# A change to a kernel

A Trainium2 kernel in raw Bass. Each change is traced through the code before it is run; then its result is given, and at the end why.

## The inputs

From the reference program:

~~~python
D_MODEL = 1024
BATCH = 1
SEQ = 512
DEPTH = 2
PLE_DIM = 256
N_EVEN = (DEPTH + 1) // 2
N_ODD = DEPTH // 2
A_WIDTH = D_MODEL // 2
A_GROUPS = 4
A_GROUP_DIM = A_WIDTH // A_GROUPS
A_CHUNK = 128
B_HEADS = 4
B_HEAD_DIM = (D_MODEL // 2) // B_HEADS
B_WIDTH = B_HEADS * B_HEAD_DIM
B_CONV = 4
B_CHUNK = 64
C_HEADS = 8
C_HEAD_DIM = D_MODEL // (2 * C_HEADS)
C_VALUE_DIM = 2 * C_HEAD_DIM
Q_BLOCK = 128
D_FF = 4 * D_MODEL
EVEN_IN = 2 * A_WIDTH + 4 * B_WIDTH + 2 * B_HEADS
NORM_EPS = 1e-6
RES_SCALE = 0.5
N_MIXERS = 2
N_GLA = (DEPTH + 1) // 2
N_NSA = DEPTH // 2
ROPE_THETA = 10000.0
NEG = -1e30
BIG = 1e9
GLA_HEADS = 4
GLA_DK = D_MODEL // 2 // GLA_HEADS
GLA_DV = D_MODEL // GLA_HEADS
GLA_QK = GLA_HEADS * GLA_DK
GLA_V = GLA_HEADS * GLA_DV
GLA_GATE_RANK = 16
GLA_GATE_NORMALIZER = 16.0
GLA_CHUNK = 64
GLA_IN = 2 * GLA_QK + GLA_V + GLA_GATE_RANK + GLA_V
NSA_HEADS = 16
NSA_GROUPS = 4
NSA_HPG = NSA_HEADS // NSA_GROUPS
NSA_DH = D_MODEL // NSA_HEADS
CMP_BLOCK = 32
def setup_inputs(seed=0):
    out = dict(first_inputs(seed))
    for name, value in second_inputs(seed + 1).items():
        if name != "x":
            out[name + "_2"] = value
    return out
def setup_inputs(seed=0):
    import zlib
    import numpy as np
    out = dict(_drawn_inputs(seed))
    spreads = {}
    factors = {'ln_ple': 3.231,
     'gla_b_gk_2': 8.0,
     'nsa_b_gate_2': 8.0,
     'nsa_pe_k_2': 52.506,
     'nsa_pe_v_2': 6.289}
    for name, (base, spread) in spreads.items():
        noise = np.random.default_rng([zlib.crc32(name.encode()), seed]).standard_normal(out[name].shape)
        drawn = base * np.exp(spread * noise) if base else spread * noise
        out[name] = __import__('jax').numpy.asarray(drawn.astype(out[name].dtype))
    for name, factor in factors.items():
        out[name] = (out[name] * factor).astype(out[name].dtype)
    return out
~~~

## The kernel

This version passes the check below. Parts that the changes do not touch are left out, as marked.

~~~python
import math
from contextlib import ExitStack
import numpy as np
import concourse.bass as bass
from concourse import mybir
F32 = mybir.dt.float32
I32 = mybir.dt.int32
U32 = mybir.dt.uint32
FR = mybir.dt.float32r
BF = mybir.dt.bfloat16
ALU = mybir.AluOpType
ACT = mybir.ActivationFunctionType
AX = mybir.AxisListType
NEG = -1.0e30
EPS = 1e-6
# ... lines 16 to 22 stand in the diff
N_CM, N_CN, N_BD, N_IR, N_INV, N_N2 = 0, 128, 256, 260, 264, 266
def constants():
    p = np.arange(128)
    j, i = p[:, None], p[None, :]
    c = np.zeros((128, C_N), np.float32)
# ... lines 28 to 32 left out
    g = np.zeros((128, G_N), np.float32)
    g[:, G_US:G_US + 128] = j < i
    for k in range(6):
        w = 2 ** k
        m = (j // (2 * w) == i // (2 * w)) & (j // w % 2 == 1) & (i // w % 2 == 0)
# ... lines 38 to 43 stand in the diff
    l = np.zeros((128, L_N), np.float32)
    l[:, L_M:L_M + 128] = (j <= i) & (j // 64 == i // 64)
    l[:, L_R:L_R + 512] = np.arange(512)[None, :] % 64 != 0
    n = np.zeros((128, N_N), np.float32)
    n2 = np.zeros((128, N_N2), np.float32)
    n[:, N_NM:N_NM + 512] = np.where(x <= j, 0, NEG)
    def rot(src):
        m = np.zeros((128, 128), np.float32)
# ... lines 52 to 59 left out
    for par in range(2):
        a = np.zeros((128, 128), np.float32)
# ... lines 62 to 76 left out
def weight_plan(I):
# ... lines 78 to 80 left out
    def F(w, c0, c1):
        plan.extend(("F", rows(w)[:, 0:8, c:c + 256]) for c in range(c0, c1, 256))
# ... lines 83 to 86 left out
    def mlp(i):
        def up(q):
            F(I["w_mlp1"][i], 1024 * q, 1024 * q + 1024)
# ... lines 90 to 99 left out
    w = I["w_in_e"][0]
    S(w, 3072, 3080)
# ... lines 102 to 109 stand in the diff
    ple(0)
    w = I["w_qkv_o"][0]
    for c in (0, 256):
        F(w, c, c + 256)
        F(w, 1024 + c, 1024 + c + 256)
    T(w, 2048, 3072)
    for c in (512, 768):
        F(w, c, c + 256)
        F(w, 1024 + c, 1024 + c + 256)
# ... lines 119 to 123 left out
    F(w, 0, 1024)
    T(w, 1024, 2048)
    F(w, 2064, 3088)
# ... lines 127 to 138 left out
class Tally:
    def wait_ge(self, *a, **k):
        return self
    then_inc = matmul = transpose = activation = copy = preload_act_table_set = dma_start = wait_ge
# ... lines 143 to 146 left out
        self.do, self.name, self.seen, self.made, self.table = do, name, {}, 0, "ln_exp"
    def wait_ge(self, sem, n):
        if sem is not None and self.seen.get(sem.name, 0) < n:
            self.seen[sem.name] = n
            self.do.wait_ge(sem, n)
# ... lines 152 to 162 left out
    def up(self, name, *event, by=1):
        self.n[name] = self.n.get(name, 0) + by
        if event:
            self.put(event, name, self.n[name])
        return self.sem(name), by
# ... lines 168 to 170 left out
    def at(self, *event):
        if not self.known:
            return None, 0
        name, n = self.value[event]
        return self.sem(name), n
# ... lines 176 to 179 left out
class Banks:
# ... lines 181 to 185 left out
    def take(self, *job, keep=False, bank=None):
# ... lines 187 to 197 left out
    def drop(self, *job):
        self.kept.discard(self.where[job][0])
    def empty(self, *job):
        b, n = self.where[job]
        return self.book.sem(f"bank{b}_read"), n - 1
    def filled(self, *job):
        return self.book.sem(f"bank{self.where[job][0]}_full"), 1
    def full(self, *job):
        b, n = self.where.get(job, (0, 1))
        return self.book.sem(f"bank{b}_full"), n
    def read(self, *job):
        return self.book.sem(f"bank{self.where[job][0]}_read"), 1
    def free(self, *job):
        b, n = self.where.get(job, (0, 1))
        return self.book.sem(f"bank{b}_read"), n
EVEN, MLP0, PLE0, ODD, MLP1, PLE1, GLA, NSA = range(8)
# ... lines 214 to 269 left out
    before = None
# ... lines 271 to 274 left out
        before = kind, pair
# ... lines 276 to 280 left out
def bass_decoder_pair(nc, I, K, out):
    with ExitStack() as ctx:
# ... lines 283 to 285 left out
        ps = Banks(book)
        up, at, now = book.up, book.at, book.now
        H = sb("H", [128, 4, 1024])
        XH = sb("XH", [128, 8, 512], FR)
        XL = sb("XL", [128, 8, 512], FR)
        NR, NS_ = 2, 3
        RAW = sb("RAW", [128, NR, 2048])
        WH = sb("WH", [128, NS_, 1024], FR)
        WL = sb("WL", [128, NS_, 1024], FR)
        with nc.sbuf_tensor("HP", [128, 2, 2, 8, 512], FR) as HP:
            pass
        with nc.sbuf_tensor("PP0", [128, 20480], F32):
            with nc.sbuf_tensor("PP", [128, 2, 2, 512], FR) as PP:
                pass
        AR = sb("AR", [128, 12, 2048])
        CS = sb("CS", [128, 1152])
        XN = sb("XN", [128, 2, 1024])
        TM = sb("TM", [128, 4, 512])
        CB = sb("CB", [128, C_N])
        COL = sb("COL", [128, 158])
        ST = sb("ST", [128, 304])
        PSUM = ctx.enter_context(nc.psum_tensor("PSUM", [128, 8, 512], F32))
        PS = [PSUM[:, i, :] for i in range(8)]
        IDT = CB[:, C_ID:C_ID + 128]
        ONE = CB[:, C_ONE:C_ONE + 128]
        UTR = CB[:, C_U:C_U + 128]
        EPSC = CB[:, C_EPS:C_EPS + 1]
        LNQC = CB[:, C_LNQ:C_LNQ + 1]
# ... lines 314 to 317 left out
        def slot(i, n=1):
            return AR[:, i:i + n, :].rearrange("p a b -> p (a b)")
# ... lines 320 to 322 left out
        def b1(ap, n):
            return ap.unsqueeze(1).broadcast_to([ap.shape[0], n, ap.shape[1]])
        def b2(ap, n):
            return ap.unsqueeze(2).broadcast_to([ap.shape[0], ap.shape[1], n])
        def quad(ap):
            return ap.rearrange("p (h t) -> p h t", h=4)
        turn = turns()
        tm_at = {name: i for i, (name, _) in enumerate(turn)}
        def tm(*name):
            return TM[:, tm_at[name] % 4, :]
        def tm_clear(*name):
            if tm_at[name] < 4:
                return None, 0
            kind, *job = turn[tm_at[name] - 4][1]
            if kind == "full":
                return ps.full(*job)
            if kind == "free":
                return ps.free(*job)
            return at(kind, *job)
        def bank(*job):
            return PS[ps.where[job][0]]
        def tt(x, o, a, b, op):
            return x.do.tensor_tensor(o, a, b, op)
        def ts(x, o, a, s1, s2, op0, op1=None):
            if op1 is None:
                return x.do.tensor_scalar(o, a, s1, None, op0)
            return x.do.tensor_scalar(o, a, s1, s2, op0, op1)
        def stt(x, o, a, s, b, op0, op1):
            return x.do.scalar_tensor_tensor(out=o, in0=a, scalar=s, in1=b, op0=op0, op1=op1)
        def act(a, o, i, func, **kw):
            if func in (ACT.Ln, ACT.Exp):
                if a.table != "ln_exp":
                    a.do.preload_act_table_set("natural_log_exp_and_others")
                a.table = "ln_exp"
            elif func not in (ACT.Square, ACT.Copy, ACT.Abs, ACT.Relu):
                a.table = func
            return a.do.activation(o, i, func, **kw)
        def step(x, instruction):
            instruction.then_inc(*up(x.name + "_step"))
            x.wait_ge(*now(x.name + "_step"))
# ... lines 363 to 369 left out
        first_part = {}
# ... lines 371 to 374 left out
        def part_views(j):
# ... lines 376 to 386 left out
            hi = WH[:, j % NS_, 0:k * c].rearrange("p (k n) -> p k n", k=k)
# ... lines 388 to 394 left out
        def act_weights(a, upto):
            while a.made <= upto and a.made < len(parts):
                j = a.made
                r, hi, _ = part_views(j)
                a.wait_ge(*at("raw", parts[j][0]))
                if j >= NS_:
                    a.wait_ge(*at("used", j - NS_))
                a.do.copy(hi, r).then_inc(*up("w_hi", "w_hi", j))
                a.made += 1
        def dve_weights(v, upto):
            while v.made <= upto and v.made < len(parts):
                j = v.made
                r, hi, lo = part_views(j)
                v.wait_ge(*at("w_hi", j))
                tt(v, lo, r, hi.bitcast(F32), ALU.subtract).then_inc(*up("w_lo", "w", j))
                u, i, n = parts[j]
                if i == n - 1:
                    book.same(("raw_split", u), ("w", j))
                v.made += 1
        def part(p, kind):
# ... lines 415 to 417 left out
            _, hi, lo = part_views(j)
# ... lines 419 to 430 left out
        def several(p, job, items, bank=None):
# ... lines 432 to 436 left out
        def turned(p, job, items, bank=None):
# ... lines 438 to 444 left out
        def feat_slowly(p, job, n, bank, count, before=0):
            for t in range(4):
                p.wait_ge(*at("xl", n, t, 1))
            j, hi, lo = part(p, "F")
# ... lines 449 to 463 left out
        def feat(p, job, n, kind="F", keep=False):
            for t in range(4):
                p.wait_ge(*at("xl", n, t, 1))
            j, hi, lo = part(p, kind)
# ... lines 468 to 493 left out
        def toks(p, tag, ready, n_parts=4, kind="T", xs=None, tail=False, head=False, mid=(), after=None,
# ... lines 495 to 529 left out
        def normed(n):
            def ready(p, j, t):
                p.wait_ge(*at("xl", n, t, 1))
            return ready
# ... lines 534 to 604 left out
        def rest_of_x(x, n, t, h):
            x.wait_ge(*at("x_hi", n, t, h))
            hi = XH[:, 4 * h:4 * h + 4, 128 * t:128 * t + 128]
# ... lines 608 to 641 left out
        def pe_mlp(p, l):
# ... lines 643 to 649 left out
            def down(q, c):
                last = q == 3
                toks(p, ("down", l, q, c), hid_ready(l, q), xs=(HP[:, q % 2, 0], HP[:, q % 2, 1]), tail=last and c == 1,
                     after=(lambda t: pe_ready(p, n + 1, t)) if last and c else None)
# ... lines 654 to 699 left out
        def dve_mlp(v, l):
            n = (MLP0, MLP1)[l]
            def up_(q):
                for m in range(8):
# ... lines 704 to 708 left out
                    hi = HP[:, q % 2, 0, m, :]
# ... lines 710 to 726 left out
            for k in range(2):
                v.wait_ge(*at("p_hi", l, k))
                hi = PP[:, 0, k, :]
# ... lines 730 to 741 left out
        def pe_ple(p, l):
# ... lines 743 to 747 left out
            def after(t):
# ... lines 749 to 754 left out
        def act_ple(a, l):
            n = (PLE0, PLE1)[l]
            for c in range(2):
                for t in (1, 3):
                    a.wait_ge(*ps.full("pv", l, c, t))
                    a.do.copy(PV[:, t, 512 * c:512 * c + 512], bank("pv", l, c, t)[:, :]).then_inc(*ps.read("pv", l, c, t))
                act_weights(a, first_part["pv", l, c] + 3)
            for c in range(2):
                j = first_part["pg", l, c]
                act_weights(a, j + (5 if c == 0 else 3))
                for t in range(4):
                    g = GTE[:, t, 512 * c:512 * c + 512]
                    a.wait_ge(*ps.full("pg", l, c, t))
                    act(a, g, bank("pg", l, c, t)[:, :], ACT.Exp, scale=-1.0).then_inc(*ps.read("pg", l, c, t))
                    a.wait_ge(*ps.free("pg", l, c, t))
                    step(a, act(a, g, g, ACT.Ln, bias=ONEC))
                    act(a, g, g, ACT.Exp, scale=-1.0).then_inc(*up("ple_gate", "ple_gate", l, c, t))
# ... lines 772 to 807 left out
                    dve_half(v, n + 1, 3)
                    dve_weights(v, j + 6)
# ... lines 810 to 815 stand in the diff
        def nv(i):
            return slot(i).rearrange("p (n h t) -> p n h t", n=4, h=4)
        GR, BR, KB, QN, KN, VT = hv(0), hv(1), hv(2), hv(3), hv(4), hv(5)
        QKV = (QN, KN, VT)
        QKV_LATER = [(j, m) for j in range(3) for m in range(4)][2:]
        EZ = slot(6).rearrange("p (m t) -> p m t", m=4)
        UT = slot(7).rearrange("p (m t) -> p m t", m=4)
# ... lines 823 to 828 left out
        mu, va = slot(9)[:, 1536:1552], slot(9)[:, 1552:1568]
        VB, KD, AT, QK, Y = nv(9), nv(10), nv(11), nv(1), nv(0)
        XY = slot(8).rearrange("p (n s h t) -> p n s h t", n=4, s=2, h=4)
        M = slot(5)[:, 0:1024].rearrange("p (n h t) -> p n h t", n=4, h=4)
# ... lines 833 to 839 stand in the diff
        def heads_of(b, l, r):
# ... lines 841 to 844 left out
        def pe_gate(p, g):
            p.wait_ge(*at("vn"))
            p.wait_ge(*ps.free("ws"))
            several(p, ("gate", g), lambda b: [
                (b[:, 128 * n:128 * n + 128], VG[:, n, 128 * g:128 * g + 128], WT[:, g, :]) for n in range(4)])
        def pe_l2(p, j, ms):
            for m in ms:
                p.wait_ge(*at("sq", j, m))
                several(p, ("l2", j, m), lambda b: [(b[:, :], ONE, tm("sq", j, m))])
        def pe_token_form(p, name, n, src):
            turned(p, (name, n), lambda b: [(b[:, 128 * h:128 * h + 128], src[:, h, n, :]) for h in range(4)])
        def pe_products(p, n):
# ... lines 857 to 859 left out
            several(p, ("qk", n), lambda b: heads_of(b, lambda h: KN[:, h, n, :], lambda h: QN[:, h, n, :]))
        def pe_even(p):
# ... lines 862 to 865 left out
            feats_first(p, [("es",), ("qkv", 0, 0), ("qkv", 0, 1)], EVEN, "SFF",
                        [lambda: pe_turn(p, EVEN, 2), lambda: pe_turn(p, EVEN, 3), rows_turned])
            p.wait_ge(*ps.free("es"))
            turned(p, ("few_t", "e"), lambda b: [
                (b[:, 8 * t:8 * t + 8], tm("few", "e")[0:8, 128 * t:128 * t + 128]) for t in range(4)])
            def decay_sums():
                p.wait_ge(*at("g"))
                several(p, ("gc",), lambda b: [(b[:, 0:16], UTR, gg)])
            def after(t):
                if t == 0:
                    pe_row(p, "g", 2)
                elif t == 1:
# ... lines 878 to 884 stand in the diff
                if i < 3:
                    pe_row(p, "b", 1 + i)
# ... lines 887 to 910 stand in the diff
                for _ in range(n):
                    next(pieces)
            beside(3)
            for n in range(4):
# ... lines 915 to 928 stand in the diff
                    p.wait_ge(*ps.free("m", lv, n))
                    several(p, ("xy", lv, n), lambda b: [
# ... lines 931 to 937 stand in the diff
                several(p, ("m", 6, n), lambda b: [(b[l, 64 * h:64 * h + 64], AT[u, n, h, l], XY[u, n, 0, h, :])
                                                   for h in range(4)])
            for n in range(4):
                p.wait_ge(*ps.free("m", 6, n))
# ... lines 942 to 954 stand in the diff
                        p.wait_ge(*at("w", w))
                        m = chain(p, bank(*job)[:, :], three(lambda k: (XH[:, 2 * i + k, cs], XL[:, 2 * i + k, cs]),
# ... lines 957 to 963 stand in the diff
                            m.then_inc(*up("w_used", "used", w))
                    yield
            products = [x for c in range(2) for x in [gm(c)] * 4]
            def gm_product():
                next(products.pop(0))
            def head_norm(n):
# ... lines 970 to 975 stand in the diff
                    p.wait_ge(*at("kg"))
                    several(p, ("ks", n), lambda b: heads_of(b, lambda h: KB[:, h, n, :], lambda h: SS[:, h, :]))
                    gm_product()
                    p.wait_ge(*ps.free("ks", n))
                p.wait_ge(*at("y_zero"))
                p.wait_ge(*at("y_diagonal", n))
# ... lines 982 to 1006 stand in the diff
            for c in range(2):
                toks(p, ("eo", c), heads_ready, 2, xs=(XH[:, 4:8, :], XL[:, 4:8, :]), tail=True,
                     after=(lambda t: pe_ready(p, MLP0, t)) if c else None)
        def act_row(a, w, n):
            a.wait_ge(*ps.full("row", w, n))
            a.do.copy((GR if w == "g" else BR)[:, :, n, :], quad(bank("row", w, n)[:, :])).then_inc(*ps.read("row", w, n))
        def act_squares(a, j, ms):
            for m in ms:
                a.wait_ge(*at("qkv", j, m))
                a.wait_ge(*tm_clear("sq", j, m))
                act(a, tm("sq", j, m), QKV[j][:, m, :, :].rearrange("p n t -> p (n t)"), ACT.Square).then_inc(
                    *up("sq", "sq", j, m))
        def act_l2(a, j, ms):
            for m in ms:
                x = tm("sq", j, m)
                a.wait_ge(*ps.full("l2", j, m))
                act(a, x, bank("l2", j, m)[:, :], ACT.Ln, bias=EPSC).then_inc(*ps.read("l2", j, m))
                a.wait_ge(*ps.free("l2", j, m))
                bias = {"bias": LNQC} if j == 0 else {}
# ... lines 1026 to 1032 stand in the diff
            a.wait_ge(*ps.full("few_t", "e"))
            pv = bank("few_t", "e")[:, 0:32].rearrange("p (n a h) -> p n a h", n=4, a=2)
            act(a, v4(beta), pv[:, :, 0, :], ACT.Sigmoid).then_inc(*up("beta", "beta"))
            a.wait_ge(*ps.free("few_t", "e"))
            step(a, act(a, e1, gy, ACT.Abs))
            step(a, act(a, e1, e1, ACT.Exp, scale=-1.0))
            act(a, e1, e1, ACT.Ln, bias=ONEC).then_inc(*up("soft", "soft"))
            a.wait_ge(*at("a_log"))
            act(a, ST[:, 12:16], ST[:, 12:16], ACT.Exp).then_inc(*up("soft", "a_exp"))
            def conv(j, m):
# ... lines 1043 to 1045 left out
                act(a, y, bank("qkv", j, m)[:, :], ACT.Copy, scale=col(R_CV + 36 + 4 * j + m)).then_inc(
# ... lines 1047 to 1058 left out
            for t in range(4):
                a.wait_ge(*ps.full("ev", t))
                act(a, VG[:, t, :], bank("ev", t)[:, :], ACT.Gelu_apprx_tanh).then_inc(*ps.read("ev", t))
                if t == 0:
                    act_row(a, "g", 2)
                elif t == 1:
                    act_row(a, "g", 3)
                    a.wait_ge(*at("ec_diff"))
                    act(a, ec, ec, ACT.Exp).then_inc(*up("ec", "ec"))
                    act(a, v4(gr), GR[:, :, :, 127].rearrange("p h n -> p n h"), ACT.Exp).then_inc(*up("ec", "gl"))
                elif t == 3:
                    act_row(a, "b", 0)
            act_weights(a, j + 6)
            def z_gate(m):
                a.wait_ge(*ps.full("ez", m))
                act(a, EZ[:, m, :], bank("ez", m)[:, :], ACT.Silu).then_inc(*ps.read("ez", m))
                act_weights(a, first_part["ez", m] + 3)
            def gate(m):
                a.wait_ge(*ps.full("eu", m))
                a.wait_ge(*tm_clear("gu", m))
                act(a, tm("gu", m), bank("eu", m)[:, :], ACT.Gelu_apprx_tanh).then_inc(*ps.read("eu", m))
                act_weights(a, first_part["eu", m] + 3)
            for i, (j, m) in enumerate(QKV_LATER):
# ... lines 1082 to 1159 stand in the diff
                    if c:
                        act_ready(a, MLP0, t, j + 1)
# ... lines 1162 to 1164 left out
        def dve_row(v, w, n):
            v.wait_ge(*at("g"))
            v.wait_ge(*at("beta"))
            v.wait_ge(*tm_clear("row", w, n))
            src, base = (gg, UTR) if w == "g" else (beta, IDT)
            tt(v, quad(tm("row", w, n)), b1(base, 4), b2(v4(src)[:, n, :], 128), ALU.mult).then_inc(*up("row", "row", w, n))
        def dve_gate(v, g):
            v.wait_ge(*ps.full("gate", g))
            v.wait_ge(*at("bs"))
            stt(v, quad(UT[:, g, :]), quad(bank("gate", g)[:, :]), col(R_VG + g), b1(BS[:, 128 * g:128 * g + 128], 4),
                ALU.mult, ALU.add).then_inc(*ps.read("gate", g))
        def dve_l2(v, j, ms):
            for m in ms:
                x = QKV[j][:, m, :, :].rearrange("p n t -> p (n t)")
                v.wait_ge(*at("l2_scale", j, m))
                tt(v, x, x, tm("sq", j, m), ALU.mult).then_inc(*up("l2", "l2", j, m))
        def dve_token_form(v, name, n, dst, sc):
            v.wait_ge(*ps.full(name, n))
            v.wait_ge(*ps.free("gate", 3))
            v.wait_ge(*at("ec"))
# ... lines 1185 to 1223 stand in the diff
            pv = bank("few_t", "e")[:, 0:32].rearrange("p (n a h) -> p n a h", n=4, a=2)
            tt(v, v4(gy), pv[:, :, 1, :], b1(ST[:, 8:12], 4), ALU.add).then_inc(*ps.read("few_t", "e"))
# ... lines 1226 to 1228 left out
            stt(v, v4(gg), v4(gy), -1.0, b1(ST[:, 12:16], 4), ALU.mult, ALU.mult).then_inc(*up("g", "g"))
# ... lines 1230 to 1245 left out
            v.wait_ge(*ps.full("gc"))
            v.do.tensor_copy(gc, bank("gc")[:, 0:16]).then_inc(*ps.read("gc"))
# ... lines 1248 to 1254 left out
            v.wait_ge(*ps.free("gc"))
            tt(v, v4(ec), GR[:, :, :, 127].rearrange("p h n -> p n h"), v4(gc), ALU.subtract).then_inc(
# ... lines 1257 to 1260 left out
            def gate(m):
                v.wait_ge(*ps.free("eu", m))
                v.wait_ge(*ps.free("gate", m))
                tt(v, UT[:, m, :], UT[:, m, :], tm("gu", m), ALU.mult).then_inc(*up("ut", "ut", m))
                dve_weights(v, first_part["eu", m] + 3)
            for i, (j, m) in enumerate(QKV_LATER):
# ... lines 1267 to 1269 left out
                if i == 0:
                    v.wait_ge(*ps.free("ev", 3))
                    step(v, v.do.tensor_reduce(mu, vg, AX.X, ALU.add))
                    ts(v, mu, mu, 1.0 / 128, None, ALU.mult).then_inc(*up("v_mean", "v_mean"))
                elif i == 2:
# ... lines 1275 to 1308 stand in the diff
                    m = tt(v, M[:, n, :, :], bank("m", lv, n)[:, 0:256].rearrange("p (h t) -> p h t", h=4),
                           b1(LM[lv], 4), ALU.mult)
                    m.then_inc(*ps.read("m", lv, n))
                if lv <= 4:
                    dve_token_form(v, "kd", lv - 1, KD, ec)
                for n in range(4):
                    v.wait_ge(*ps.full("xy", lv, n))
                    v.wait_ge(*at("y0", n))
# ... lines 1317 to 1325 stand in the diff
                    tt(v, slot(2), slot(2), slot(0), ALU.mult).then_inc(*up("kg", "kg"))
                if lv == 3:
                    v.wait_ge(*ps.full("qk", 3))
# ... lines 1329 to 1334 stand in the diff
                tt(v, XL[:, g, :], UT[:, g, :], hi.bitcast(F32), ALU.subtract).then_inc(*up("gm_lo", "gm_lo", g))
            def gm_add(c, t):
                o = H[:, t, 512 * c:512 * c + 512]
                v.wait_ge(*ps.full("eg", c, t))
                tt(v, o, o, bank("eg", c, t)[:, :], ALU.add).then_inc(*ps.read("eg", c, t))
# ... lines 1340 to 1378 stand in the diff
                    o = H[:, t, 512 * c:512 * c + 512]
                    v.wait_ge(*ps.full("eo", c, t))
                    v.wait_ge(*ps.free("eg", c, t))
# ... lines 1382 to 1387 left out
        def pool_even(g):
            g.wait_ge(*at("xl", EVEN, 3, 1))
            load(g, "c_gdn", ("c_gdn",), CS[:, 0:G_N], K["c_gdn"])
# ... lines 1391 to 1395 left out
            tt(g, vg, vg, b2(mu, 128), ALU.subtract).then_inc(*up("centred", "centred"))
            g.wait_ge(*at("v_scale"))
# ... lines 1398 to 1406 stand in the diff
        lam, qg, sg = ST[:, 8:12], ST[:, 12:13], ST[:, 13:14]
        OQ, OK = (slot(i, 2).rearrange("p (m t) -> p m t", m=8) for i in (0, 2))
# ... lines 1409 to 1432 left out
        def pe_odd(p):
# ... lines 1434 to 1449 left out
            def pv(h):
                b = ps.take("ov", h, bank=5)
                p.wait_ge(*ps.empty("ov", h))
# ... lines 1453 to 1486 left out
            toks(p, ("oo", 0), odd_ready, mid=[lambda i=i: round_(i) for i in range(NO, LAST_ROUND + 1)], often=True,
                 banks=(0, 1, 2, 3))
# ... lines 1489 to 1698 left out
        def dve_out_add(v, i, t):
            Y, _ = out_slots(i)
# ... lines 1701 to 2033 left out
        F = slot(9).rearrange("p (l g c) -> p l g c", l=16, g=4)
# ... lines 2035 to 2074 left out
        def pe_nsa(p):
# ... lines 2076 to 2185 left out
            def values(u):
# ... lines 2187 to 2189 left out
                if br is None:
# ... lines 2191 to 2194 left out
                    for j in range(4):
                        x = p.do.matmul(o[:, 128 * j:128 * j + 128],
                                        VC[:, (m0 + j) // 2, 2 * (j % 2):2 * (j % 2) + 2, :].rearrange("p e d -> p (e d)"),
                                        PCT[:, 128 * (j // 2):128 * (j // 2) + 128], start=j == 0, stop=False,
                                        skip_group_check=True)
# ... lines 2200 to 2232 left out
        def act_nsa(a):
# ... lines 2234 to 2272 left out
            def z_gate(m):
                z = NZ[:, m, :]
                a.wait_ge(*ps.full("nz", m))
                a.wait_ge(*ps.full("cmp", 1, 1))
                step(a, act(a, z, bank("nz", m)[:, :], ACT.Exp, scale=-1.0))
                step(a, act(a, z, z, ACT.Ln, bias=ONEC))
                act(a, z, z, ACT.Exp, scale=-1.0).then_inc(*up("nz_sig", "nz_sig", m))
                act_weights(a, first_part["nz", m] + 3)
# ... lines 2281 to 2331 left out
        def dve_nsa(v):
# ... lines 2333 to 2425 left out
            def z_gate(m):
                z = NZ[:, m, :]
                v.wait_ge(*at("nz_sig", m))
                tt(v, z, bank("nz", m)[:, :], z, ALU.mult).then_inc(*ps.read("nz", m))
                dve_weights(v, first_part["nz", m] + 3)
# ... lines 2431 to 2452 left out
            def scale(u):
# ... lines 2454 to 2680 left out
~~~

## The check

Each version is built for the chip and then run in the instruction-level simulator with its race detector on. The run must end, and the outputs must be finite and agree with the reference within bounds. A version can fail by a data race, a semaphore race, a deadlock, NaN or inf, wrong values, a read of memory that it has not written, or a refusal by the build. The simulator fills memory that was never written with NaN and refuses most reads of bytes that still belong to an earlier tile. The race detector takes semaphore waits and drains, with what follows from them, as order. Queue order serves between TensorE's matmuls and transposes, except in the row-tile case below; on another engine it does not order a compute instruction's write after an earlier compute instruction's read, whatever the distance. It also counts as data races, when nothing orders them, two engines on one PSUM bank and 32-partition quadrant, reads included; two matmuls from different row tiles of one tiling mode into one bank and quadrant; and two Pool instructions in which different Q7 cores both read or both write the same 16 partitions, the cores being counted from each operand's start partition. A wait on an engine's compute instruction covers its earlier compute instructions. Most reads of SBUF or PSUM bytes last written under another tensor's name are refused, padding included.

## Change 1, to the kernel above

~~~diff
--- before.py
+++ after.py
@@ -16,7 +16,7 @@
 LAM_INIT = 0.8 - 0.6 * math.exp(-0.3)
 C_ID, C_ONE, C_U, C_EPS, C_LNQ = 0, 128, 256, 384, 385
 C_N = 386
-G_US, G_LM, G_L0T, G_N = 0, 128, 448, 512
+G_US, G_LM, G_L0T, G_ID, G_N = 0, 128, 448, 512, 576
 A_B, A_K, A_N = 0, 512, 640
 L_M, L_R, L_N = 0, 128, 640
 N_NM, N_P, N_DA, N_DB, N_N = 0, 512, 640, 896, 1152
@@ -38,6 +38,7 @@
         at = G_LM + 64 * (k - 1) if k else G_L0T
         for b in (slice(0, 64), slice(64, 128)):
             g[b, at:at + 64] = m[b, b] if k else m.T[b, b]
+            g[b, G_ID:G_ID + 64] = np.eye(64)
     x = np.arange(512)[None, :] - 384
     b = np.where(x <= j, (x - j).astype(np.float32), np.float32(NEG)).astype(np.float32)
     b = np.concatenate([b, (j // 64 == i // 64).astype(np.float32)], 1)
@@ -102,8 +103,8 @@
     F(w, 1024, 1280)
     T(w, 512, 1024)
     F(w, 1280, 2560)
+    F(w, 0, 512)
     F(w, 2560, 3072)
-    F(w, 0, 512)
     T(I["w_out_e"][0], 0, 1024, 0, 4)
     T(I["w_out_e"][0], 0, 1024, 4, 8)
     mlp(0)
@@ -810,6 +811,7 @@
         UST = CS[:, G_US:G_US + 128]
         LM = [None] + [CS[:, G_LM + 64 * k:G_LM + 64 * k + 64] for k in range(5)]
         L0T = CS[:, G_L0T:G_L0T + 64]
+        IDC = CS[:, G_ID:G_ID + 64]
         HALVES = slice(0, 64), slice(64, 128)
         def hv(i):
             return slot(i).rearrange("p (h n t) -> p h n t", h=4, n=4)
@@ -833,7 +835,7 @@
         SS = quad(slot(7)[:, 0:512])
         RR = [quad(slot(5)[:, 1024 * i:1024 * i + 512]) for i in range(2)]
         VN = [quad(slot(5)[:, 1024 * i + 512:1024 * i + 1024]) for i in range(2)]
-        DT = [XN[:, 0, 0:512], XN[:, 0, 512:1024], XN[:, 1, 0:512], XN[:, 1, 512:1024]]
+        DT = [quad(XN[:, n // 2, 512 * (n % 2):512 * (n % 2) + 512]) for n in range(4)]
         beta, gy, e1, gg, gc, ec, gr = (ST[:, 16 + 16 * i:32 + 16 * i] for i in range(7))
         def v4(ap):
             return ap.rearrange("p (n h) -> p n h", n=4)
@@ -878,7 +880,7 @@
                     pe_row(p, "g", 3)
                 elif t == 3:
                     pe_row(p, "b", 0)
-            toks(p, ("ev",), normed(EVEN), after=after,
+            toks(p, ("ev",), normed(EVEN), after=after, banks=(0, 1, 2, 3),
                  mid=[decay_sums, lambda: pe_row(p, "g", 0), lambda: pe_row(p, "g", 1)])
             for i, (j, m) in enumerate(QKV_LATER):
                 feat(p, ("qkv", j, m), EVEN)
@@ -887,24 +889,22 @@
                 if i == 2:
                     p.wait_ge(*at("ws"))
                     turned(p, ("ws",), lambda b: [(b[:, 128 * g:128 * g + 128], WS[:, g, :]) for g in range(4)])
-                if i in (3, 4):
-                    pe_l2(p, 0, (2 * i - 6, 2 * i - 5))
-                elif i == 6:
-                    pe_gate(p, 0)
-                elif i == 7:
-                    for g in range(1, 4):
+                if i in (2, 3):
+                    pe_l2(p, 0, (2 * i - 4, 2 * i - 3))
+                elif i in (7, 8):
+                    pe_l2(p, 1, (2 * i - 14, 2 * i - 13))
+                if i in (8, 9):
+                    for g in (2 * i - 16, 2 * i - 15):
                         pe_gate(p, g)
-                elif i in (8, 9):
-                    pe_l2(p, 1, (2 * i - 16, 2 * i - 15))
-            feat(p, ("ez", 0), EVEN)
+            feat(p, ("eu", 0), EVEN)
             for n in range(4):
                 p.wait_ge(*at("qkv", 2, 3))
                 pe_token_form(p, "vb", n, VT)
-            feat(p, ("ez", 1), EVEN)
+            feat(p, ("eu", 1), EVEN)
             for n in range(4):
                 pe_products(p, n)
             def dense():
-                for job in [("ez", 2), ("ez", 3)] + [("eu", m) for m in range(4)]:
+                for job in [("eu", 2), ("eu", 3)] + [("ez", m) for m in range(4)]:
                     yield from feat_slowly(p, job, EVEN, None, 8)
             pieces = dense()
             def beside(n):
@@ -915,14 +915,14 @@
                 p.wait_ge(*at("y0", n))
                 several(p, ("m0", n), lambda b: [(b[c, 64 * h:64 * h + 64], XY[c, n, 1, h, :], IDT[c, c])
                                                  for h in range(4) for c in HALVES])
-            beside(1)
+            beside(2)
             for lv in range(1, 6):
                 for n in range(4):
                     p.wait_ge(*(ps.free("m0", n) if lv == 1 else ps.free("xy", lv - 1, n)))
                     several(p, ("m", lv, n), lambda b: [(b[c, 64 * h:64 * h + 64], AT[c, n, h, c], XY[c, n, 0, h, :])
                                                         for h in range(4) for c in HALVES])
-                beside(1)
                 if lv <= 4:
+                    beside(1)
                     p.wait_ge(*at("l2", 1, 3))
                     pe_token_form(p, "kd", lv - 1, KN)
                 for n in range(4):
@@ -931,7 +931,8 @@
                         x for h in range(4) for c in HALVES for x in (
                             (b[c, 64 * h:64 * h + 64], XY[c, n, 1, h, :], M[c, n, h, :]),
                             (b[c, 256 + 64 * h:320 + 64 * h], M[c, n, h, :], XY[c, n, 1, h, :]))])
-                beside(2 if lv < 5 else 1)
+                if lv <= 4:
+                    beside(3 if lv == 1 else 2)
             u, l = HALVES
             for n in range(4):
                 p.wait_ge(*ps.free("xy", 5, n))
@@ -942,13 +943,12 @@
                 several(p, ("yu", n), lambda b: [(b[u, 64 * h:64 * h + 64], M[l, n, h, :], XY[l, n, 1, h, :])
                                                  for h in range(4)])
             def gm(c):
-                for t in range(4):
-                    ps.take("eg", c, t, keep=True)
                 got = [part(p, "T") for _ in range(2)]
                 first_part["eg", c] = got[0][0]
                 for t in range(4):
                     job = ("eg", c, t)
                     cs = slice(128 * t, 128 * t + 128)
+                    ps.take(*job)
                     p.wait_ge(*ps.empty(*job))
                     p.wait_ge(*at("gm_lo", 3))
                     for i, (w, hi, lo) in enumerate(got):
@@ -957,7 +957,6 @@
                                                        lambda k: (hi[:, k, :], lo[:, k, :]), 2), i == 0, i == 1)
                         if i == 1:
                             m.then_inc(*ps.filled(*job))
-                            ps.drop(*job)
                             if t == 3:
                                 book.put(("used", w), f"bank{ps.where[job][0]}_full", ps.where[job][1])
                         elif t == 3:
@@ -970,6 +969,21 @@
                 p.wait_ge(*at("head", n))
                 several(p, ("hn", n), lambda b: [(b[:, :], ONE, tm("head", n))])
                 ps.drop("o", n)
+            def carried(n):
+                ps.take("o", n, keep=True)
+                p.wait_ge(*ps.empty("o", n))
+                p.wait_ge(*at("qd"))
+                if n:
+                    for h in range(4):
+                        p.do.matmul(bank("o", n)[:, 128 * h:128 * h + 128], SS[:, h, :], QN[:, h, n, :], start=h == 0,
+                                    stop=False, skip_group_check=True)
+            def within(n):
+                p.wait_ge(*at("qk_decayed", n))
+                for h in range(4):
+                    m = p.do.matmul(bank("o", n)[:, 128 * h:128 * h + 128], VN[n % 2][:, h, :], QK[:, n, h, :],
+                                    start=n == 0 and h == 0, stop=True, skip_group_check=True)
+                m.then_inc(*ps.filled("o", n))
+            gm_product()
             for n in range(4):
                 if n:
                     p.wait_ge(*ps.free("sn", n - 1))
@@ -982,25 +996,15 @@
                 p.wait_ge(*ps.free("yu", n))
                 several(p, ("vn", n), lambda b: heads_of(
                     b, lambda h: Y[:, n, h, :], lambda h: (RR[n % 2] if n else VB[:, n, :, :])[:, h, :]))
-                if n < 3:
-                    gm_product()
-                if n:
-                    head_norm(n - 1)
+                carried(n)
                 p.wait_ge(*ps.free("vn", n))
                 if n < 3:
                     p.wait_ge(*ps.free("kd", n))
                     several(p, ("sn", n), lambda b: heads_of(b, lambda h: KD[:, n, h, :], lambda h: VN[n % 2][:, h, :]))
-                b = ps.take("o", n, keep=True)
-                p.wait_ge(*ps.empty("o", n))
-                p.wait_ge(*at("qd"))
-                for h in range(4):
-                    o = PS[b][:, 128 * h:128 * h + 128]
-                    if n:
-                        p.do.matmul(o, SS[:, h, :], QN[:, h, n, :], start=True, stop=False)
-                    m = p.do.matmul(o, VN[n % 2][:, h, :], QK[:, n, h, :], start=n == 0, stop=True)
-                m.then_inc(*ps.filled("o", n))
-            while products:
                 gm_product()
+                if n:
+                    head_norm(n - 1)
+                within(n)
             head_norm(3)
             def heads_ready(p, j, t):
                 p.wait_ge(*at("hx", t))
@@ -1026,7 +1030,7 @@
                 act(a, x, x, ACT.Exp, scale=-0.5, **bias).then_inc(*up("l2_scale", "l2_scale", j, m))
         def act_decays(a, n):
             a.wait_ge(*at("decay_diff", n))
-            act(a, DT[2 * (n % 2)], DT[2 * (n % 2)], ACT.Exp).then_inc(*up("decay", "decay", n))
+            act(a, DT[n], DT[n], ACT.Exp).then_inc(*up("decay", "decay", n))
         def act_even(a):
             j = first_part["es",]
             act_weights(a, j + 3)
@@ -1082,78 +1086,81 @@
                 conv(j, m)
                 if i < 3:
                     act_row(a, "b", 1 + i)
-                if i in (1, 2):
-                    act_squares(a, 0, (2 * i - 2, 2 * i - 1))
+                if i == 1:
+                    act_squares(a, 0, range(4))
                 elif i == 3:
                     a.wait_ge(*at("centred"))
                     act(a, sq, vg, ACT.Square).then_inc(*up("v_squared", "v_squared"))
-                elif i in (4, 5):
-                    act_l2(a, 0, (2 * i - 8, 2 * i - 7))
-                    if i == 5:
-                        a.wait_ge(*at("v_var"))
-                        step(a, act(a, va, va, ACT.Ln, scale=1.0 / 128, bias=EPSC))
-                        act(a, va, va, ACT.Exp, scale=-0.5).then_inc(*up("v_scale", "v_scale"))
-                elif i in (6, 7):
-                    act_squares(a, 1, (2 * i - 12, 2 * i - 11))
-                    act_decays(a, i - 6)
+                elif i == 4:
+                    act_l2(a, 0, range(4))
+                    for n in range(4):
+                        act_decays(a, n)
+                    a.wait_ge(*at("v_var"))
+                    step(a, act(a, va, va, ACT.Ln, scale=1.0 / 128, bias=EPSC))
+                    act(a, va, va, ACT.Exp, scale=-0.5).then_inc(*up("v_scale", "v_scale"))
+                elif i == 6:
+                    act_squares(a, 1, range(4))
                 elif i == 9:
-                    act_l2(a, 1, (0, 1))
-            z_gate(0)
-            act_l2(a, 1, (2, 3))
-            z_gate(1)
-            act_decays(a, 2)
-            act_decays(a, 3)
-            z_gate(2)
+                    act_l2(a, 1, range(4))
+                    a.wait_ge(*at("gl"))
+                    act(a, slot(0), slot(0), ACT.Exp).then_inc(*up("decayed", "decayed"))
+            gate(0)
+            gate(1)
+            for n in range(4):
+                a.wait_ge(*ps.full("qk", n))
+                a.do.copy(QK[:, n, :, :], quad(bank("qk", n)[:, :])).then_inc(*ps.read("qk", n))
+            gate(2)
             for n in range(4):
                 a.wait_ge(*ps.full("m0", n))
                 a.do.copy(XY[:, n, 0, :, :], bank("m0", n)[:, 0:256].rearrange("p (h t) -> p h t", h=4)).then_inc(
                     *ps.read("m0", n))
-            a.wait_ge(*at("gl"))
-            a.wait_ge(*at("decay_strict", 3))
-            act(a, slot(0), slot(0), ACT.Exp).then_inc(*up("decayed", "decayed"))
-            z_gate(3)
+            gate(3)
             for m in range(4):
-                gate(m)
+                z_gate(m)
             u, l = HALVES
+            for g in range(4):
+                a.wait_ge(*at("ut", g))
+                a.wait_ge(*ps.full("ez", 3))
+                a.do.copy(XH[:, g, :], UT[:, g, :]).then_inc(*up("gm_hi", "gm_hi", g))
             a.wait_ge(*at("qd"))
             for n in range(4):
                 a.wait_ge(*ps.free("xy", 5, n))
                 a.do.copy(Y[u, n, :, u], XY[u, n, 1, :, :])
                 a.do.copy(Y[l, n, :, l], XY[l, n, 1, :, :]).then_inc(*up("y_diagonal", "y_diagonal", n))
-                a.wait_ge(*ps.full("m", 6, n))
-                a.do.copy(M[l, n, :, :], bank("m", 6, n)[l, 0:256].rearrange("p (h t) -> p h t", h=4)).then_inc(
-                    *ps.read("m", 6, n))
-            for n in range(4):
                 a.wait_ge(*ps.full("yu", n))
                 act(a, Y[u, n, :, l], bank("yu", n)[u, 0:256].rearrange("p (h t) -> p h t", h=4), ACT.Copy,
                     scale=-1.0).then_inc(*ps.read("yu", n))
-            for g in range(4):
-                a.wait_ge(*at("ut", g))
-                a.wait_ge(*ps.full("eu", 3))
-                a.do.copy(XH[:, g, :], UT[:, g, :]).then_inc(*up("gm_hi", "gm_hi", g))
-            def head_norm(n):
+            def head_square(n):
+                a.wait_ge(*ps.full("o", n))
+                a.wait_ge(*tm_clear("head", n))
+                act(a, tm("head", n), bank("o", n)[:, :], ACT.Square).then_inc(*up("head", "head", n))
+            def head_scale(n):
                 x = tm("head", n)
                 a.wait_ge(*ps.full("hn", n))
                 act(a, x, bank("hn", n)[:, :], ACT.Ln, scale=1.0 / 128, bias=EPSC).then_inc(*ps.read("hn", n))
                 a.wait_ge(*ps.free("hn", n))
                 act(a, x, x, ACT.Exp, scale=-0.5).then_inc(*up("head_scale", "head_scale", n))
-                c = slice(128 * n, 128 * n + 128)
+            def head_half(n):
                 a.wait_ge(*ps.free("o", n))
-                a.do.copy(XH[:, 4:8, c], quad(x)).then_inc(*up("hx_hi", "hx_hi", n))
+                a.do.copy(XH[:, 4:8, 128 * n:128 * n + 128], quad(tm("head", n))).then_inc(*up("hx_hi", "hx_hi", n))
             for n in range(4):
-                if n == 2:
-                    act_weights(a, first_part["eg", 0] + 4)
                 a.wait_ge(*ps.full("vn", n))
                 if n == 0:
                     a.wait_ge(*ps.full("yu", 3))
                 a.do.copy(VN[n % 2], quad(bank("vn", n)[:, :])).then_inc(*ps.read("vn", n))
                 if n:
-                    head_norm(n - 1)
-                a.wait_ge(*ps.full("o", n))
-                a.wait_ge(*tm_clear("head", n))
-                act(a, tm("head", n), bank("o", n)[:, :], ACT.Square).then_inc(*up("head", "head", n))
+                    head_square(n - 1)
+                if n == 2:
+                    act_weights(a, first_part["eg", 0] + 4)
+                if n > 1:
+                    head_half(n - 2)
+                if n:
+                    head_scale(n - 1)
+            head_square(3)
             act_weights(a, first_part["eg", 1] + 4)
-            head_norm(3)
+            head_half(2)
+            head_scale(3)
+            head_half(3)
             for c in range(2):
                 j = first_part["eo", c]
                 for t in range(4):
@@ -1185,39 +1192,32 @@
             tt(v, dst[:, n, :, :], quad(bank(name, n)[:, :]), b2(v4(sc)[:, n, :], 128), ALU.mult).then_inc(
                 *ps.read(name, n))
         def dve_decays(v, n):
-            d, d2 = quad(DT[2 * (n % 2)]), quad(DT[2 * (n % 2) + 1])
-            if n >= 2:
-                v.wait_ge(*ps.free("qk", n - 2))
             v.wait_ge(*at("gl"))
             for h in range(4):
-                m = ts(v, d[:, h, :], GR[:, h, n, :], v4(gc)[:, n, h:h + 1], 0.0, ALU.subtract, ALU.min)
+                m = ts(v, DT[n][:, h, :], GR[:, h, n, :], v4(gc)[:, n, h:h + 1], 0.0, ALU.subtract, ALU.min)
             m.then_inc(*up("decay_diff", "decay_diff", n))
+        def dve_strict(v, n):
+            v.wait_ge(*at("c_gdn"))
             v.wait_ge(*at("decay", n))
-            tt(v, d2, d, b1(UST, 4), ALU.mult).then_inc(*up("decay_strict", "decay_strict", n))
+            tt(v, AT[:, n, :, :], DT[n], b1(UST, 4), ALU.mult).then_inc(*up("decay_strict", "decay_strict", n))
         def dve_products(v, n):
-            d, d2 = quad(DT[2 * (n % 2)]), quad(DT[2 * (n % 2) + 1])
             v.wait_ge(*ps.full("at", n))
             v.wait_ge(*at("decay_strict", n))
-            tt(v, AT[:, n, :, :], quad(bank("at", n)[:, :]), d2, ALU.mult).then_inc(*ps.read("at", n))
+            tt(v, AT[:, n, :, :], quad(bank("at", n)[:, :]), AT[:, n, :, :], ALU.mult).then_inc(*ps.read("at", n))
             v.wait_ge(*ps.free("at", n))
             y = XY[:, n, 1, :, :]
-            for i, c in enumerate(HALVES):
+            for c in HALVES:
                 x = tt(v, y[c], AT[c, n, :, c], b1(L0T[c], 4), ALU.mult)
             step(v, x)
-            for c in HALVES:
-                x = tt(v, y[c], b1(IDT[c, c], 4), y[c], ALU.subtract)
-            x.then_inc(*up("y0", "y0", n))
-            v.wait_ge(*ps.full("qk", n))
-            v.wait_ge(*at("decay_causal", n))
-            tt(v, QK[:, n, :, :], quad(bank("qk", n)[:, :]), d, ALU.mult).then_inc(*ps.read("qk", n))
+            tt(v, y, b1(IDC, 4), y, ALU.subtract).then_inc(*up("y0", "y0", n))
         def dve_even(v):
             v.wait_ge(*ps.full("columns"))
             v.do.tensor_copy(COL[:, 8:126], bank("columns")[:, 8:126]).then_inc(*ps.read("columns"))
             v.wait_ge(*ps.free("columns"))
-            dve_weights(v, first_part["es",] + 3)
             v.wait_ge(*ps.full("es"))
             v.wait_ge(*tm_clear("few", "e"))
             v.do.tensor_copy(tm("few", "e")[0:8, :], bank("es")[0:8, :]).then_inc(*ps.read("es"))
+            dve_weights(v, first_part["es",] + 3)
             v.wait_ge(*ps.full("few_t", "e"))
             v.wait_ge(*at("beta"))
             v.wait_ge(*at("dt"))
@@ -1275,34 +1275,35 @@
                     step(v, v.do.memset(WT, 0.0))
                     v.wait_ge(*ps.full("ws"))
                     v.do.copy_predicated(WT, b1(UTR, 4).bitcast(U32), quad(bank("ws")[:, :])).then_inc(*ps.read("ws"))
+                elif i == 3:
+                    for n in range(4):
+                        dve_decays(v, n)
                 elif i == 4:
                     v.wait_ge(*at("v_squared"))
                     v.do.tensor_reduce(va, sq, AX.X, ALU.add).then_inc(*up("v_var", "v_var"))
                 elif i == 5:
-                    dve_l2(v, 0, (0, 1))
-                elif i == 6:
-                    dve_l2(v, 0, (2, 3))
-                    dve_decays(v, 0)
-                elif i == 7:
+                    dve_l2(v, 0, range(4))
+                elif i in (6, 7):
+                    for n in (2 * i - 12, 2 * i - 11):
+                        dve_strict(v, n)
+                elif i == 9:
                     dve_gate(v, 0)
-                    dve_decays(v, 1)
-                elif i == 8:
-                    for g in range(1, 4):
-                        dve_gate(v, g)
-            dve_l2(v, 1, (0, 1))
-            dve_weights(v, first_part["ez", 0] + 3)
-            dve_l2(v, 1, (2, 3))
+                    dve_gate(v, 1)
+            dve_gate(v, 2)
+            dve_gate(v, 3)
+            dve_l2(v, 1, range(4))
             v.wait_ge(*at("l2", 1, 3))
             v.wait_ge(*ps.free("row", "b", 3))
             tt(v, slot(2), slot(4), slot(1), ALU.mult).then_inc(*up("kb", "kb"))
+            dve_weights(v, first_part["eu", 0] + 3)
             for n in range(4):
                 dve_token_form(v, "vb", n, VB, beta)
-            dve_weights(v, first_part["ez", 1] + 3)
+            gate(0)
+            dve_weights(v, first_part["eu", 1] + 3)
             for n in range(4):
-                if n >= 2:
-                    dve_decays(v, n)
                 dve_products(v, n)
-            dve_weights(v, first_part["ez", 2] + 3)
+            gate(1)
+            gate(2)
             for lv in range(1, 6):
                 for n in range(4):
                     v.wait_ge(*ps.full("m", lv, n))
@@ -1317,9 +1318,9 @@
                     tt(v, XY[:, n], XY[:, n], bank("xy", lv, n)[:, :].rearrange("p (s h t) -> p s h t", s=2, h=4),
                        ALU.subtract).then_inc(*ps.read("xy", lv, n))
                 if lv == 1:
-                    dve_weights(v, first_part["ez", 3] + 3)
-                else:
-                    gate(lv - 2)
+                    gate(3)
+                elif lv <= 4:
+                    dve_weights(v, first_part["ez", lv - 2] + 3)
                 if lv == 2:
                     v.wait_ge(*at("decayed"))
                     v.wait_ge(*ps.full("at", 3))
@@ -1329,6 +1330,13 @@
                     tt(v, slot(3), slot(3), slot(0), ALU.mult).then_inc(*up("kg", "qd"))
                     v.wait_ge(*at("qd"))
                     v.do.memset(Y[HALVES[1], :, :, HALVES[0]], 0.0).then_inc(*up("y_zero", "y_zero"))
+                if lv == 4:
+                    dve_weights(v, first_part["ez", 3] + 3)
+            l = HALVES[1]
+            for n in range(4):
+                v.wait_ge(*ps.full("m", 6, n))
+                v.do.tensor_copy(M[l, n, :, :], bank("m", 6, n)[l, 0:256].rearrange("p (h t) -> p h t", h=4)).then_inc(
+                    *ps.read("m", 6, n))
             for g in range(4):
                 v.wait_ge(*at("gm_hi", g))
                 hi = XH[:, g, :]
@@ -1340,39 +1348,43 @@
                 if t == 3:
                     dve_weights(v, first_part["eg", c] + 4)
             adds = [(c, t) for c in range(2) for t in range(4)]
-            def head_norm(n):
+            def head_gain(n):
                 x = quad(tm("head", n))
                 c = slice(128 * n, 128 * n + 128)
                 v.wait_ge(*at("head_scale", n))
                 v.wait_ge(*ps.free("ez", 3))
                 step(v, stt(v, x, x, col(R_OG), EZ[:, :, c], ALU.mult, ALU.mult))
                 tt(v, x, quad(bank("o", n)[:, :]), x, ALU.mult).then_inc(*ps.read("o", n))
+            def head_rest(n):
+                c = slice(128 * n, 128 * n + 128)
                 v.wait_ge(*at("hx_hi", n))
                 hi = XH[:, 4:8, c]
-                tt(v, XL[:, 4:8, c], x, hi.bitcast(F32), ALU.subtract).then_inc(*up("hx_lo", "hx", n))
+                tt(v, XL[:, 4:8, c], quad(tm("head", n)), hi.bitcast(F32), ALU.subtract).then_inc(*up("hx_lo", "hx", n))
+            gm_add(*adds.pop(0))
             for n in range(4):
                 if n:
                     v.wait_ge(*ps.full("ks", n))
                     v.wait_ge(*ps.free("vb", n))
                     tt(v, RR[n % 2], VB[:, n, :, :], quad(bank("ks", n)[:, :]), ALU.subtract).then_inc(*ps.read("ks", n))
                     gm_add(*adds.pop(0))
-                if n < 3:
-                    gm_add(*adds.pop(0))
-                if n:
-                    head_norm(n - 1)
                 if n == 0:
                     v.wait_ge(*ps.full("sn", n))
                     v.do.tensor_copy(SS, quad(bank("sn", n)[:, :])).then_inc(*ps.read("sn", n))
                 elif n < 3:
-                    v.wait_ge(*ps.full("o", n))
+                    v.wait_ge(*ps.full("sn", n))
                     v.wait_ge(*ps.free("sn", n - 1))
                     for h in range(4):
                         m = stt(v, SS[:, h, :], SS[:, h, :], v4(gr)[:, n, h:h + 1], bank("sn", n)[:, 128 * h:128 * h + 128],
                                 ALU.mult, ALU.add)
                     m.then_inc(*ps.read("sn", n))
-            while adds:
                 gm_add(*adds.pop(0))
-            head_norm(3)
+                if n > 1:
+                    head_rest(n - 2)
+                if n:
+                    head_gain(n - 1)
+            head_rest(2)
+            head_gain(3)
+            head_rest(3)
             for c in range(2):
                 j = first_part["eo", c]
                 for t in range(4):
@@ -1398,9 +1410,12 @@
             g.wait_ge(*at("centred"))
             tt(g, vg, vg, b2(va, 128), ALU.mult).then_inc(*up("vn", "vn"))
             for n in range(4):
-                d = quad(DT[2 * (n % 2)])
                 g.wait_ge(*at("decay_strict", n))
-                tt(g, d, d, b1(UTR, 4), ALU.mult).then_inc(*up("decay_causal", "decay_causal", n))
+                tt(g, DT[n], DT[n], b1(UTR, 4), ALU.mult).then_inc(*up("decay_causal", "decay_causal", n))
+            for n in range(4):
+                g.wait_ge(*ps.free("qk", n))
+                g.wait_ge(*at("decay_causal", n))
+                tt(g, QK[:, n, :, :], QK[:, n, :, :], DT[n], ALU.mult).then_inc(*up("qk_decayed", "qk_decayed", n))
         BLK = CS[:, A_K:A_K + 128]
         DL = slot(11)[:, 0:256].rearrange("p (a d) -> p a d", a=4)
         DP = slot(11)[:, 256:384].rearrange("p (a d) -> p a d", a=2)
~~~

### Trace

1. The hunks in order:
   - Constants: G_ID at columns 512 to 575, G_N = 576. CS is 1152 wide.
   - Weight plan: the 512 columns from 0 (eu) now come before 2560 to 3072 (ez), then the T units of w_out_e.
   - Views: IDC is new. DT's four 512-column views of XN become `quad` views, one used for each n.
   - PE: "ev" banks are fixed. The l2 and gate jobs move, eu comes before ez, and the `beside` counts change.
   - PE products: "eg" banks are no longer kept. `carried` and `within` split the "o" group, and `gm_product` calls move.
   - ACT: squares, l2, decays, QK copies, gates and the head loop are reordered, and `act_weights(a, first_part["eg", 0] + 4)` moves inside n == 2.
   - DVE: decays, strict masks into AT, the IDC subtraction, the M copy for m 6, the head loop and `gm_add` positions.
   - Pool: the causal mask on DT and the QK multiply.

2. Does the new constant have a writer and room? `g[b, G_ID:G_ID + 64] = np.eye(64)` fills both halves. `CS[:, 0:G_N]` loads 576 columns, and `dve_strict` waits on "c_gdn" before `dve_products` on the same engine uses IDC. In `tt(v, y, b1(IDC, 4), y, ALU.subtract)` the shapes are [128, 4, 64] throughout, and `step(v, x)` waits for the previous products. This is sound.

3. DT[n] is `XN[:, n // 2, 512 * (n % 2):...]`. For n = 0 it is row 0, 0 to 511; for n = 3 it is row 1, 512 to 1023. These are four disjoint regions. DVE writes decay_diff, ACT waits for it, DVE reads after "decay", and Pool writes after "decay_strict". The chain is closed by those waits, and the dropped `ps.free("qk", n - 2)` wait guarded a sharing that is gone.

4. QK is now written by ACT from the bank. Pool waits `ps.free("qk", n)` and "decay_causal" before multiplying in SBUF. Both inputs are SBUF, so Pool touches no PSUM. PE waits on "qk_decayed" in `within`. QK is nv(1), over BR in slot 1. "kb" reads slot 1 on DVE, and each qk product uses KN and QN only, but its PE queue position follows the at products with KB, which wait for kb in left-out lines (857 to 859). That order cannot be read here.

5. Does the split "o" group keep its bits? The Trainium skill's page on PSUM says a first matmul clears the bits of the whole bank over the quadrants written. For n = 1, `start=h == 0` in `carried` clears once. Heads 1 to 3 find clear bits and overwrite, and `within` has start False and adds. For n = 0 nothing is carried, and `start=n == 0 and h == 0` clears once. The bank is kept until `ps.drop("o", n)`. The sums are right.

6. Count the `beside` calls: 3, 2, then lv 1 gives 1 + 3, and lv 2 to 4 give 3 each. The total is 18 for six jobs. The earlier version gave 3 + 1 + 4·3 + 2 = 18. They agree.

7. Count products. PE calls one before the loop, one at n = 0, and two each at n = 1, 2, 3, so 8. DVE pops one before, one at n = 0 and two for each later n, so 8. In order:
   - before the loop: (0,0)
   - n = 0: (0,1)
   - n = 1: (0,2) after ks, (0,3) after sn
   - n = 2: (1,0) after ks 2 and before vn 2, then (1,1)
   - n = 3: (1,2), (1,3)

8. Which weights do these need, and who makes them when? Let J = first_part["eg", 0]. An F job uses one part (8·128 = 1024 columns, the width of a WH slot), and ez is now the last F block, so first_part["ez", 3] = J − 1. `z_gate(3)` runs `act_weights(a, first_part["ez", m] + 3)`, making parts up to J + 2. DVE's `dve_weights(v, first_part["ez", 3] + 3)` stops at J + 2 as well. Product c = 0 uses J and J + 1; c = 1 uses J + 2 and J + 3, since `got` takes two parts and the loop waits `p.wait_ge(*at("w", w))` for each.

9. When does ACT make J + 3? After `z_gate(3)` the printed ACT code has the gm_hi copies, the Y copies and then the n loop. No `act_weights` stands there until `if n == 2: act_weights(a, first_part["eg", 0] + 4)`. In that trip it comes after `a.wait_ge(*ps.full("vn", n))` with n = 2, the VN copy and `head_square(1)`. Before the change it was the first line of trip 2, before the vn wait.

10. PE at n = 2: the vn 2 matmuls stand after `gm_product()`, which is (1,0). Its i = 1 half waits for "w" of J + 3. That needs w_hi of J + 3 from ACT, which waits for vn 2 to be full. PE waits on ACT and ACT on PE.

11. DVE reaches its own version sooner. At n = 1 the second `gm_add` is (0,3), where `if t == 3: dve_weights(v, first_part["eg", c] + 4)` asks for J + 3 and J + 4. It waits on w_hi J + 3. DVE therefore never reaches n = 2, where it reads ks 2 and writes RR[0]. PE waits `ps.free("ks", n)` for n = 2 before vn 2 even without its weight wait. ACT's wait for vn 2 cannot be met.

12. Could a different part count break the cycle? `XH[:, 2 * i + k, cs]` uses k in 0 and 1, so one T part is 2·512 = 1024, filling a slot. With NS_ = 3, J + 3 needs the slot of J, used until (0,3). That product is at PE n = 1 and completes, so the slot is free; only the ACT position blocks. No printed route makes J + 3 earlier.

13. Is the n = 1 trip reachable? ACT at n = 1 copies vn 1, squares o 0, and scales with hn 0, which PE issues at n = 1 after (0,3). Part J + 2 is not needed for c = 0. DVE's sn 1 update waits on sn 1, which PE issues after `ps.free("vn", 1)`. All progress up to the cycle.

14. Remaining places, briefly. At i = 1, ACT now takes all four "sq" turns for j = 0; `turns()` is left out, so which row event clears the last cannot be fixed here. M's lower half is now written by DVE, and "yu" waits in PE are partly in left-out lines 942ff. Neither shows a certain earlier fault in the printed lines.

15. Weighing: the possible races rest on unseen lines. The three-engine cycle, DVE n = 1 on w_hi J + 3, ACT on vn 2, PE on ks 2 and on J + 3, holds on every schedule. The forecast is that the run stops in a deadlock.

Verdict before the run: it deadlocks (chance of passing: 4 in 100).

### Result

The version deadlocked.

~~~text
DeadlockException: Deadlock detected!
simulate(): machine quiescent with 22 timeline(s) still parked — deadlock:
  core 0 I-11581: parked on SemWait { wait: SyncWait { sync_type: semaphore, id: 113, ant_name: Some("bank5_full"), wait_mode: sem_ge_imm, wait_value: Some(18), wait_reg: None }, receive_overhead_ns: 8 }
  core 0 I-14580: parked on SemWait { wait: SyncWait { sync_type: semaphore, id: 123, ant_name: Some("w_hi"), wait_mode: sem_ge_imm, wait_value: Some(29), wait_reg: None }, receive_overhead_ns: 7 }
  core 0 I-1712: parked on SemWait { wait: SyncWait { sync_type: semaphore, id: 167, ant_name: Some("w_lo"), wait_mode: sem_ge_imm, wait_value: Some(29), wait_reg: None }, receive_overhead_ns: 29 }
[cut]
~~~

## Trying a fix

Steps 9 to 11 found this. The plan gives J = 25, so `w_hi` 29 is DVE's wait and `w_lo` 29 PE's, both for part 28, J + 3; `bank5_full` 18 is likely ACT's vn 2 wait. The message is cut. `act_weights` must precede that wait.

~~~diff
--- before.py
+++ after.py
@@ -1145,4 +1145,6 @@
                 a.do.copy(XH[:, 4:8, 128 * n:128 * n + 128], quad(tm("head", n))).then_inc(*up("hx_hi", "hx_hi", n))
             for n in range(4):
+                if n == 2:
+                    act_weights(a, first_part["eg", 0] + 4)
                 a.wait_ge(*ps.full("vn", n))
                 if n == 0:
@@ -1151,6 +1153,4 @@
                 if n:
                     head_square(n - 1)
-                if n == 2:
-                    act_weights(a, first_part["eg", 0] + 4)
                 if n > 1:
                     head_half(n - 2)
~~~

ACT reaches trip 2 after `head_scale(0)`, whose hn 0 follows product (0,3), so the slots of J and J + 1 are released and J + 3 and J + 4 can be made. DVE then reaches ks 2 and PE product (1,0). The later request for J + 6 follows `head_square(3)`, which needs nothing behind DVE's add of (1,3). A race over TM or aliased slots in left-out lines remains the main risk. Chance of passing: 77 in 100.

The patched version passed the check.

The run confirms that the ring is gone and that no race or wrong value was hidden behind it in the simulator; the patched version was not run on a chip. The patch cures the fault and gives up one line of the change: the VN copy of trip 2 again stands behind the two weight copies. `head_square(1)` stands behind them too; before the change that square ended trip 1, ahead of them. Trip 1, between `head_square(n - 1)` and `head_scale(n - 1)`, would also break the ring by the code, untested.

## Why change 1 failed

The rule comes from the code: each queue runs in order, and the waits form a ring. Before the change, ACT's weight call opened trip 2, which alone kept the ring open, as the patch shows. The product (1, 0) also stood behind the "vn" 2 matmuls on PE, and DVE's add of (0, 3), with its weight call, stood behind its read of "ks" 2. By the code those two orders together would keep the ring open as well, but PE's order alone would not: by step 11, DVE's wait for J + 3 ahead of "ks" 2 is enough to hold back "vn" 2. The Trainium skill's page on debugging hangs lists unsatisfiable waits as a cause of hangs, so a chip would hang too (not run).

The trace in hindsight. The forecast was right, by the true cause. Steps 9 to 11 decided it. The result settles the part numbering of step 8, and the patched version's pass shows that the slot of step 12 was no obstacle. One slip is in step 15: "PE on ks 2 and on J + 3". PE is parked on `w_lo`; `ps.free("ks", n)` for n = 2 stands after that product and was never reached. Step 14 also errs in placing "yu" waits in "left-out lines 942ff": the wait `p.wait_ge(*ps.free("m", 6, n))` stands in the printed kernel, and the "yu" matmuls after it stand in the diff. Step 4's queue order for the at products rested on left-out lines, as did step 14's doubt about `turns()`. The patched version keeps those lines, and its pass settles them for the simulator.

To carry over. When products that consume streamed weight parts move earlier in a pipelined loop, or a call that makes the parts moves later, find the call on each engine that makes each part. Check that no wait before it depends on a result that is queued, on any engine, behind a wait for that part.
